# A change to a kernel

A Trainium2 kernel in raw Bass. Each change is traced through the code before it is run; then its result is given, and at the end why.

## The inputs

From the reference program:

~~~python
D_MODEL = 1024
BATCH = 1
SEQ = 256
DEPTH = 2
PLE_DIM = 256
DIFF_HEADS = 8
DIFF_HEAD_DIM = 64
DIFF_V_DIM = 2 * DIFF_HEAD_DIM
MLA_HEADS = 8
MLA_Q_RANK = 384
MLA_KV_RANK = 256
MLA_NOPE_DIM = 64
MLA_ROPE_DIM = 32
MLA_V_DIM = 64
ROPE_THETA = 10000.0
REL_BUCKETS = 32
REL_MAX_DIST = 128
DENSE_FF = 2816
N_EXPERTS = 8
TOP_K = 2
EXPERT_FF = 3584
EXPERT_BLOCK = 128
Q_BLOCK = 128
EPS = 1e-5
DEEPNORM_ALPHA = (2.0 * DEPTH) ** 0.25
DEEPNORM_BETA = (8.0 * DEPTH) ** -0.25
N_DENSE = (DEPTH + 1) // 2
N_MOE = DEPTH // 2
DIFF_Q_COLS = DIFF_HEADS * 2 * DIFF_HEAD_DIM
DIFF_K_COLS = DIFF_HEADS * 2 * DIFF_HEAD_DIM
DIFF_V_COLS = DIFF_HEADS * DIFF_V_DIM
GATE_COLS = 2 * D_MODEL
IN_SIZES = (DIFF_Q_COLS, DIFF_K_COLS, DIFF_V_COLS, MLA_Q_RANK, MLA_KV_RANK, MLA_ROPE_DIM, GATE_COLS)
IN_SPLIT_IDX = [sum(IN_SIZES[:j + 1]) for j in range(len(IN_SIZES) - 1)]
IN_COLS = sum(IN_SIZES)
GRID_W = 64
EPS_2 = 1e-6
A_HEADS = 8
A_KV_HEADS = 2
A_HEAD_DIM = 64
A_BLOCK = 128
def setup_inputs(seed=0):
    out = dict(first_inputs(seed))
    for name, value in second_inputs(seed + 1).items():
        if name != "x":
            out[name + "_2"] = value
    return out
def setup_inputs(seed=0):
    import zlib
    import numpy as np
    out = dict(_drawn_inputs(seed))
    spreads = {}
    factors = {'b_gate': 4.847,
     'diff_subln_g': 3.43,
     'mla_q_norm_g': 4.995,
     'mla_kv_norm_g': 7.088,
     'q_norm_g_2': 8.0,
     'k_norm_g_2': 8.0}
    for name, (base, spread) in spreads.items():
        noise = np.random.default_rng([zlib.crc32(name.encode()), seed]).standard_normal(out[name].shape)
        drawn = base * np.exp(spread * noise) if base else spread * noise
        out[name] = jnp.asarray(drawn.astype(out[name].dtype))
    for name, factor in factors.items():
        out[name] = (out[name] * factor).astype(out[name].dtype)
    return out
~~~

## The kernel

This version passes the check below. Parts that the changes do not touch are left out, as marked.

~~~python
import math
from contextlib import ExitStack
from dataclasses import dataclass
import concourse.bass as bass
from concourse import mybir
from concourse.alu_op_type import AluOpType as ALU
F32 = mybir.dt.float32
F32R = mybir.dt.float32r
I32 = mybir.dt.int32
I16 = mybir.dt.int16
ACT = mybir.ActivationFunctionType
AX = mybir.AxisListType
# ... lines 13 to 18 left out
ALL = slice(None)
# ... lines 20 to 41 left out
    def up(self, name, *keys, by=1):
        if name not in self.sems:
            self.sems[name] = self.new(name)
        self.n[name] = self.n.get(name, 0) + by
        for key in keys:
            self.found[key] = (self.sems[name], self.n[name])
        return self.sems[name], by
    def at(self, *key):
        if self.known is None:
            return None, 0
        return self.known[key]
    def counted(self):
        self.known, self.found, self.n = self.found, {}, {}
class Memory:
    def __init__(self, nc, ctx):
        self.nc, self.serial = nc, 0
        t = lambda name, shape, dt=F32, c=ctx, side=None: self.new(name, shape, dt, c, side)
        hl = lambda name, shape, c, side=None: (self.new(name + "h", shape, F32R, c, side),
                                                self.new(name + "l", shape, F32R, c, side))
        self.ps = [ctx.enter_context(nc.psum_tensor(f"ps{i}", [128, 1024], F32)) for i in range(4)]
# ... lines 62 to 65 left out
        self.xT = hl("xT", [128, 8, 256], ctx, "right")
        self.ident = t("ident", [128, 128])
# ... lines 68 to 140 left out
    def moe(self, t, hl, c):
        self.y1 = t("y", [128, 2, 1024], F32, c)
        with ExitStack() as c0:
            self.gate, self.mask = t("gate", [128, 2, 8], F32, c0), t("mask", [128, 2, 8], F32, c0)
# ... lines 145 to 151 stand in the diff
                self.pf1, self.pTe1, self.gE1, self.gP1 = self.ple(t, hl, c1)
                self.lgt, self.rv = t("lgt", [128, 2, 8], F32, c1), t("rv", [128, 8], F32, c1)
# ... lines 154 to 159 stand in the diff
            self.gm, self.odn = t("gm", [128, 4, 2, 512], F32, c0), t("odn", [128, 2, 8, 64], F32, c0)
            with ExitStack() as c1:
# ... lines 162 to 206 left out
    def __init__(self, stage, x, W, form, kt, n0, w, needs=()):
        self.stage, self.x, self.form, self.kt, self.n0, self.w, self.needs = stage, x, form, kt, n0, w, needs
# ... lines 209 to 213 left out
class Plan:
# ... lines 215 to 239 left out
    def mixer(self, i):
        a, m = self.a, self.m
        W = a["w_in"][i]
# ... lines 243 to 247 left out
        for cb in range(2):
# ... lines 249 to 286 left out
        for cb in (2, 3, 0, 1):
            job += self.gemm(("g", i, cb), "gate", m.xT, W, "a", 8, 3744 + 512 * cb, 512, xt)
        for cb in range(2):
# ... lines 290 to 306 left out
        for cb in range(2):
# ... lines 308 to 311 left out
        for cb in range(2):
# ... lines 313 to 316 left out
    def ffn(self, i):
# ... lines 318 to 320 left out
        for cb in range(2):
# ... lines 322 to 326 left out
        if i == 0:
            o += pg[0] + pg[1]
            for cb in range(6):
                for nm, W in (("w1", a["dense_w1"][0]), ("w3", a["dense_w3"][0])):
                    o += self.gemm((nm, cb), "ffn", m.xT, W, "b", 8, 512 * cb, min(512, 2816 - 512 * cb), xt)
            for cb in range(2):
                o += self.gemm(("w2", cb), "ffn", m.hT, a["dense_w2"][0], "a", 22, 512 * cb, 512,
                               [("hT", c) for c in range(6)])
# ... lines 335 to 366 stand in the diff
        o += [("rms", f"n{l}")]
        xt = [("xT", f"n{l}", 1)]
# ... lines 369 to 393 left out
        for cb in range(2):
            o += self.gemm(("od", l, cb), "merge2", m.obT3, a["w_o_dn_2"][l], "a", 4, 512 * cb, 512, [("odT", l)])
        o += [("mdT", l, 0), ("mdT", l, 1)]
        for cb in range(2):
# ... lines 398 to 434 left out
        for cb in range(6):
# ... lines 436 to 444 left out
class Engine:
    def __init__(self, k, e):
        self.e, self.p, self.m, self.a, self.c = e, k.plan, k.m, k.a, k.counts
        self.at = k.counts.at
        self.prev, self.next_unit, self.tiles = None, 0, 2
    def up(self, name, *keys):
        sem, by = self.c.up(name, *keys)
        self.prev = (sem, self.c.n[name])
        return sem, by
# ... lines 454 to 458 left out
    def psum(self, *key):
        return self.m.ps[self.p.slot[key]]
# ... lines 461 to 500 left out
        self.prev, self.next_unit = state
class Tensor(Engine):
# ... lines 503 to 511 left out
    def fill(self, key, *free):
        s = min((s for s in range(4) if s not in self.open), key=lambda s: self.used[s])
        self.touch(s)
        for f in self.free[s]:
            self.e.wait_ge(*self.at(*f))
        self.free[s] = free
        self.p.slot[key] = s
        return self.m.ps[s]
# ... lines 520 to 526 left out
    def do(self, step):
        what, a = step[0], step[1:]
# ... lines 529 to 580 left out
        elif what == "pT":
            self.e.wait_ge(*self.at("ld", "pf", a[0]))
            self.turned("ple", self.m.pf if a[0] == 0 else self.m.pf1, ("pT",) + a, 0, 2)
        elif what == "count":
# ... lines 585 to 592 stand in the diff
            self.scatter(*a)
        elif what == "ctr":
# ... lines 595 to 607 left out
        elif what in ("dd", "de", "kq", "gram", "qkT", "t0", "lq", "lu", "du", "s1", "s2"):
# ... lines 609 to 628 left out
        ps, (xh, xl) = self.psum(*g), G.x
# ... lines 630 to 646 left out
    def unit(self, g, j):
# ... lines 648 to 653 left out
        (xh, xl), kt, last = G.x, G.kt, j == len(G.units) - 1
# ... lines 655 to 658 left out
        ps = self.psum(*g)
# ... lines 660 to 693 left out
        else:
            tiles = reversed(range(self.tiles)) if G.form == "m" else range(2)
            if early:
# ... lines 697 to 706 left out
                tiles = ()
# ... lines 708 to 733 left out
        ps = self.fill(key, key)
# ... lines 735 to 742 left out
            self.tile("ln", self.m.hrm, tag, t, ("rms", tag, t, 0), ("rms", tag, t, 1))
        elif tag != "f1":
            self.tile("ln", self.m.x, tag, t, *([("ld", "x", t)] * 2 if tag == "x0" else [("ln", tag, t, c) for c in range(2)]))
    def tile(self, stage, src, tag, t, *ready):
        ps = self.fill(("xT", tag, t), ("xT", tag, t))
        self.awake(ps, {("n0", 0): 12, ("f20", 1): 3, ("f21", 1): 3}.get((tag, t), 0))
        for c in range(2):
            self.e.wait_ge(*self.at(*ready[c]))
            for k in range(4 * c, 4 * c + 4):
                ins = self.e.transpose(ps[:, k * 128:k * 128 + 128], src[:, t, k * 128:k * 128 + 128], self.m.ident[:, :])
            ins.then_inc(*self.up("turned_" + stage, ("full", "xT", tag, t, c)))
# ... lines 754 to 758 left out
        ps = self.fill(key, key)
# ... lines 760 to 765 left out
        e, m, key = self.e, self.m, ("far", i)
        ps = self.fill(key, ("bias", i))
# ... lines 768 to 780 left out
        e, m, ps = self.e, self.m, self.psum("far", i)
# ... lines 782 to 800 left out
        ps = self.fill(("ms", i, hp), ("ms", i, hp))
# ... lines 802 to 810 left out
        ps = self.fill(key, key)
# ... lines 812 to 818 left out
        ps = self.fill(("mp", i, hp), ("ob", i, hp))
# ... lines 820 to 832 left out
        ps = self.fill(("ds", i, h), ("ds", i, h))
# ... lines 834 to 841 left out
        ps = self.fill(("dv", i, h), ("oa", i, h))
# ... lines 843 to 849 left out
        ps = self.psum("dv", i, h)
# ... lines 851 to 856 left out
        ins = e.matmul(ps[:, 512:640], m.wT[:, b, 256:384], v(0), start=True, stop=True)
        ins.then_inc(*self.up("mm_diff", ("full", "dv", i, h)))
        self.close("dv", i, h)
    def counts(self):
# ... lines 861 to 867 stand in the diff
    def open_expert(self, g):
        G, u = self.p.gemms[g], self.p.unit[g, 0]
        ps, (xh, xl), w = self.fill(g, ("ev",) + g), G.x, G.w
# ... lines 871 to 878 left out
    def count_tokens(self):
        e, m = self.e, self.m
        ps = self.fill(("pos",), ("cnt",))
        e.wait_ge(*self.at("mask"))
        e.wait_ge(*self.at("ld", "tri"))
        e.matmul(ps[:, 0:8], m.tri[:, 0, :], m.mask[:, 0, :], start=True, stop=True)
        e.matmul(ps[:, 8:16], m.tri[:, 1, :], m.mask[:, 0, :], start=True, stop=False)
        e.matmul(ps[:, 8:16], m.tri[:, 0, :], m.mask[:, 1, :], start=False, stop=True)
# ... lines 887 to 905 stand in the diff
        for s in range(2):
            for q in range(2):
                o = s * 256 + q * 128
                ins = e.transpose(ps[:, o:o + 128], m.selg[:, q, s * 128:s * 128 + 128], m.ident[:, :])
        ins.then_inc(*self.up("turned_moe", ("full", "turn", ex)))
    def across(self, ex, cb):
        e, m = self.e, self.m
        ps = self.fill(("ac", ex, cb), ("hTe", ex, cb))
# ... lines 914 to 918 left out
        ins.then_inc(*self.up("turned_moe", ("full", "ac", ex, cb)))
    def scatter(self, ex, cb):
        e, m = self.e, self.m
        ps = self.fill(("sc", ex, cb), ("y", ex, cb))
        e.wait_ge(*self.at("selgT", ex))
        e.wait_ge(*self.at("ev", "e2", ex, cb))
# ... lines 925 to 931 left out
        key = ("ctr", l, j)
        ps = self.fill(key, key)
# ... lines 934 to 941 left out
        ps = self.fill(("gTq", l), ("gTq", l))
# ... lines 943 to 948 left out
        ps = self.fill(("gTk", l), ("gTk", l))
# ... lines 950 to 958 left out
        ps = self.fill(("gs", l, hp), ("gexp", l, hp))
# ... lines 960 to 967 left out
        ps = self.fill(("gp", l, hp), ("ob2", l, hp))
# ... lines 969 to 978 left out
        if what in ("dd", "de", "kq", "gram", "qkT"):
# ... lines 980 to 984 left out
    def delta_front(self, what, l, t=0, d=0):
        e, m = self.e, self.m
        key = (what, l, t, d) if what in ("de", "qkT") else (what, l, t) if what != "dd" else (what, l)
# ... lines 988 to 1044 left out
        key = (what,) + a
# ... lines 1046 to 1076 left out
        ps = self.fill(("u", l, step), ("u", l, step, 1))
# ... lines 1078 to 1094 left out
    def delta_scan(self, what, l, step, n):
        e, m, N = self.e, self.m, (l, step, n)
        first, S = step == 0 and n == 0, m.S[n % 2]
        rows = [slice(64 * (n ^ d), 64 * (n ^ d) + 64) for d in range(2)]
        half = lambda h: slice(64 * (h % 2), 64 * (h % 2) + 64)
# ... lines 1100 to 1129 left out
        ps = self.fill(("s2",) + N, ("S",) + N)
# ... lines 1131 to 1148 left out
def half(k):
# ... lines 1150 to 1152 left out
def bands(ps, n=2):
    return ps[:, :].rearrange("p (t n) -> p t n", t=n)
# ... lines 1155 to 1164 left out
class Scalar(Engine):
# ... lines 1166 to 1173 left out
    def high(self, stage, key, src, dst):
        self.e.wait_ge(*self.at("full", *key))
        self.e.activation(dst, src, ACT.Copy).then_inc(*self.up("hi_" + stage, ("hiT",) + key))
# ... lines 1177 to 1183 left out
    def do(self, step):
        e, m, what, a = self.e, self.m, step[0], step[1:]
# ... lines 1186 to 1236 left out
        elif what == "gates":
            c = slice(2 * a[1], 2 * a[1] + 2)
            e.wait_ge(*self.at("ev", "g", a[0], 2 * a[1] + 1))
            e.activation(m.g[:, c], m.g[:, c], ACT.Sigmoid).then_inc(*self.up("a_gate", ("gate",) + a))
# ... lines 1241 to 1248 left out
        elif what == "pT":
            dst = m.pTe if a[0] == 0 else m.pTe1
# ... lines 1251 to 1270 stand in the diff
                .then_inc(*self.up("a_moe", ("selgT", a[0])))
        elif what == "across":
# ... lines 1273 to 1275 left out
            e.activation(m.hTe[0][:, 4 * cb:4 * cb + 4, 0:n], bands(self.psum("ac", ex, cb), 4)[:, :, 0:n], ACT.Copy) \
                .then_inc(*self.up("a_moe", ("hiT", "hTe", ex, cb)))
# ... lines 1278 to 1311 left out
        elif what in ("dd", "de", "kq", "qkT", "t0", "lq", "du", "s2"):
# ... lines 1313 to 1330 left out
    def product(self, g, G):
# ... lines 1332 to 1340 left out
        ps = self.psum(*g)
# ... lines 1342 to 1344 left out
        if nm in ("q", "k"):
            dst = m.qT if nm == "q" else m.kT
# ... lines 1347 to 1350 left out
        elif nm in ("cq", "ck"):
            dst = m.cq if nm == "cq" else m.ck
# ... lines 1353 to 1363 left out
        elif nm == "w1":
            if g[1]:
                e.wait_ge(*self.at("ev", "w3", g[1] - 1))
            e.activation(m.sgm[:, 0:2 * G.w], ps[:, 0:2 * G.w], ACT.Sigmoid).then_inc(*self.up("a_ffn", ("sgm", g[1])))
        elif nm == "pp":
            gP = m.gP if g[1] == 0 else m.gP1
            e.activation(gP[:, :, g[2], :], bands(ps), ACT.Copy).then_inc(*self.up("a_ple", ("ev",) + g))
        elif nm == "pg":
            if g[2]:
                e.wait_ge(*self.at("py", g[1], 0))
            e.activation(m.gE[:, :, :], bands(ps), ACT.Sigmoid).then_inc(*self.up("a_ple", ("ev",) + g))
        elif nm == "pr":
            c, o = g[1], 8 if g[1] == 0 else 0
            if c == 0:
                e.activation(m.lgt[:, :, :], bands(ps)[:, :, 0:8], ACT.Copy).then_inc(*self.up("a_route", ("logits",)))
            else:
                e.wait_ge(*self.at("py", 1, c - 1))
            e.activation(m.gE1[:, :, o:THIRD], bands(ps)[:, :, o:THIRD], ACT.Sigmoid).then_inc(*self.up("a_ple", ("ev",) + g))
        elif nm == "e1":
            ex, cb = g[1:]
# ... lines 1384 to 1395 stand in the diff
            e.activation(m.cin[g[2] % 2][:, :, 2:258], bands(ps, 4), ACT.Copy).then_inc(*self.up("a_conv", ("ev",) + g))
        elif nm == "zb":
            zr, k = m.odn[:, :, :, :].rearrange("p t h n -> p t (h n)"), g[2]
            if k == 0:
                e.activation(m.bd[:, :, :], bands(ps)[:, :, 0:32], ACT.Copy).then_inc(*self.up("a_beta", ("bdv", g[1])))
# ... lines 1401 to 1404 left out
        elif nm == "gm":
            e.activation(m.gm[:, (g[2] + 2) % 4], bands(ps), ACT.Sigmoid).then_inc(*self.up("a_gate2", ("ev",) + g))
# ... lines 1407 to 1409 left out
        elif nm == "ka":
            pv = ps[:, :].rearrange("p (t h n) -> p t h n", t=2, n=64)
            e.activation(m.qk[:, :, 8:10, :], pv[:, :, 0:2, :], ACT.Copy)
            e.activation(m.va[:, :, :, :], pv[:, :, 2:4, :], ACT.Copy).then_inc(*self.up("a_grid", ("ev",) + g))
# ... lines 1414 to 1457 left out
    def heads(self, stage, key, dst, h0, hc, dk):
        self.e.wait_ge(*self.at("full", *key))
        self.e.activation(dst[:, h0:h0 + hc, :],
                          self.psum(*key)[0:dk, 0:hc * 256].rearrange("p (h n) -> p h n", h=hc), ACT.Copy) \
            .then_inc(*self.up("a_" + stage, key))
    def soft(self, stage, s, mx, sm, b, parts, ready, key, src=None):
        src = s[:, b] if src is None else src
# ... lines 1465 to 1470 left out
        ins.then_inc(*self.up("a_" + stage, key))
    def layernorm(self, tag):
# ... lines 1473 to 1477 left out
        self.root(("ln", tag, 1))
        if tag in JOINT.values():
            self.more()
        if tag != "f1":
            self.tile_high(tag, 1)
    def tile_high(self, tag, t):
        ps = bands(self.psum("xT", tag, t), 8)
        for c in range(2):
            k = slice(4 * c, 4 * c + 4)
            self.high("ln", ("xT", tag, t, c), ps[:, k, :], self.m.xT[0][:, k, t * 128:t * 128 + 128])
    def rms(self, tag):
        l = int(tag[-1])
        g = ("dn", l - 1) if tag[0] == "n" else ("wo2", l)
        if tag == "n0":
            for t in range(2):
# ... lines 1493 to 1560 left out
    def copy(self, full, key, dst, o, n, parts=0):
        src = self.psum(*full)[:, o:o + n]
# ... lines 1563 to 1565 left out
class Vector(Engine):
# ... lines 1567 to 1573 left out
    def low(self, stage, key, src, dst, sl, *keys):
        self.e.wait_ge(*self.at("hiT", *key))
        self.e.tensor_tensor(dst[1][sl], src, dst[0][sl].bitcast(F32), ALU.subtract) \
            .then_inc(*self.up("lo_" + stage, key, *keys))
    def rsqrt(self, key, dst, src, scale, eps, post=1.0):
# ... lines 1579 to 1586 left out
    def do(self, step):
        e, m, what, a = self.e, self.m, step[0], step[1:]
# ... lines 1589 to 1649 left out
        elif what == "pT":
            self.low("ple", ("pT",) + a, bands(self.psum("pT", *a), 4)[:, 0:2, :], m.pTe if a[0] == 0 else m.pTe1,
# ... lines 1652 to 1659 stand in the diff
        elif what == "route":
            self.route()
        elif what == "count":
# ... lines 1663 to 1680 stand in the diff
            self.low("moe", ("hTe", ex, cb), bands(self.psum("ac", ex, cb), 4)[:, :, 0:n], m.hTe,
                     (ALL, slice(4 * cb, 4 * cb + 4), slice(0, n)))
        elif what == "scatter" and a != (7, 1):
            yy = m.y1[:, :, 512 * a[1]:512 * a[1] + 512]
            e.wait_ge(*self.prev)
            e.wait_ge(*self.at("full", "sc", *a))
            e.tensor_tensor(yy, yy, bands(self.psum("sc", *a)), ALU.add).then_inc(*self.up("d_moe", ("y",) + a))
# ... lines 1688 to 1740 left out
        elif what in ("dd", "de", "gram", "M0", "lu", "dr", "du"):
            self.delta(what, *a)
        elif what in ("s1", "s2"):
# ... lines 1744 to 1795 left out
    def put_bias(self, i):
        e, m, ps = self.e, self.m, self.psum("far", i)
        e.wait_ge(*self.at("full", "bias", i))
        if i < 8:
            k = slice(16 * i, 16 * i + 16)
            dst = m.bias[:, :, :].rearrange("p h (a n) -> p h a n", a=3)[:, :, 0:3:2, k]
            src = bands(ps)[:, :, 0:256].rearrange("p a (n x h) -> p x h a n", x=2, h=8)
            mask = m.cmask[:, :].rearrange("p (a n) -> p a n", a=3)[:, 0:3:2, k].unsqueeze(1).broadcast_to([128, 8, 2, 16])
        else:
            k = slice(128 + 32 * (i - 8), 160 + 32 * (i - 8))
            dst = m.bias[:, :, k]
# ... lines 1807 to 1825 left out
        c1, c2 = 6.28125, 0.0019350051879882812
        c3 = 2 * math.pi - c1 - c2
        src = m.ang
# ... lines 1829 to 1848 left out
        for nm, dst, n, g, gn, o in (("cq", m.cq, 384, m.gq, "gq", 0), ("ck", m.ck, 256, m.gk, "gk", 2)):
# ... lines 1850 to 1887 left out
    def heads_out(self, stage, full, sm, ob, key):
# ... lines 1889 to 1892 left out
        for q in range(2):
            po = bands(self.psum(*full))[:, :, (1 - q) * 64:(1 - q) * 64 + 64]
            oo = ob[:, 1 - q, 128 * hp:128 * hp + 128].rearrange("p (m n) -> p m n", m=2)
            rb = sm[:, b, q::2].unsqueeze(2).broadcast_to([128, 2, 64])
# ... lines 1897 to 1953 left out
    def layernorm(self, tag):
# ... lines 1955 to 1961 left out
        for t in range(2):
# ... lines 1963 to 1968 left out
                e.tensor_tensor(yy, yy, bands(self.psum("sc", 7, 1))[:, t, :], ALU.add).then_inc(*self.up("d_moe", ("y", 7, 1)))
# ... lines 1970 to 1984 left out
            e.wait_ge(*self.at("sqrt", "ln", tag, t))
            e.reciprocal(r, r).then_inc(*self.up("d_ln"))
            e.wait_ge(*self.prev)
            for c in range(2):
                k = slice(512 * c, 512 * c + 512)
                e.scalar_tensor_tensor(x[:, t, k], y[:, t, k], r, b[:, k], ALU.mult, ALU.add) \
                    .then_inc(*self.up("d_ln", ("ln", tag, t), ("ln", tag, t, c)))
# ... lines 1992 to 1997 left out
    def add_tile(self, g, t):
        e, m = self.e, self.m
        xx, ps = (m.y0 if g[0] == "w2" else m.x)[:, t, 512:1024], bands(self.psum(*g))[:, t, :]
        e.wait_ge(*self.at("full", *g, t))
        keys = [("ev",) + g + (t,)] + ([("ev",) + g] if t else [])
        if g[0] == "wo":
            e.scalar_tensor_tensor(xx, xx, ALPHA, ps, ALU.mult, ALU.add).then_inc(*self.up("d_x", *keys))
        else:
            e.tensor_tensor(xx, xx, ps, ALU.add).then_inc(*self.up("d_x", *keys))
    def tile_low(self, tag, t):
        ps = bands(self.psum("xT", tag, t), 8)
        for c in range(2):
            k = slice(4 * c, 4 * c + 4)
            self.low("ln", ("xT", tag, t, c), ps[:, k, :], self.m.xT, (ALL, k, slice(t * 128, t * 128 + 128)),
                     *([("xT", tag, t)] if c else []))
    def product(self, g, G):
        e, m, nm = self.e, self.m, g[0]
        if g in JOINT:
            return
        if nm in ("q", "k", "v", "cq", "ck", "uq", "ukv", "pp", "pr", "e2", "dc", "gm", "qa", "ka"):
            return
        ps = self.psum(*g)
# ... lines 2020 to 2029 left out
        if nm == "g":
            for t in range(2):
                e.wait_ge(*self.at("ld", "g", *g[1:], t))
# ... lines 2033 to 2037 left out
        elif nm in ("bd", "od"):
            dst, gate = (m.m, m.g) if nm == "bd" else (m.md, m.gm)
# ... lines 2040 to 2055 left out
        elif nm in ("wo2", "dn"):
# ... lines 2057 to 2082 left out
            e.tensor_tensor(hh, bands(ps)[:, 0:self.tiles, :], hh, ALU.mult).then_inc(*self.up("d_moe", ("ev",) + g))
# ... lines 2084 to 2087 left out
            e.tensor_tensor(hh, bands(ps)[:, 0:self.tiles, :], hh, ALU.mult).then_inc(*self.up("d_moe", ("ev",) + g))
# ... lines 2089 to 2108 left out
    def rank(self):
        e, m = self.e, self.m
        e.wait_ge(*self.at("logits"))
        e.wait_ge(*self.at("ld", "rv"))
        rb = m.rv[:, :].unsqueeze(1).broadcast_to([128, 2, 8])
        wide = lambda x_: x_.unsqueeze(2).broadcast_to([128, 2, 8])
        for s in range(2):
            e.tensor_reduce(m.mm[:, s, :], m.lgt[:, :, :], AX.X, ALU.max).then_inc(*self.up("d_route"))
            e.wait_ge(*self.prev)
            e.tensor_tensor(m.ky[:, :, :], m.lgt[:, :, :], wide(m.mm[:, s, :]), ALU.is_equal).then_inc(*self.up("d_route"))
            e.wait_ge(*self.prev)
            e.tensor_tensor(m.ky[:, :, :], m.ky[:, :, :], rb, ALU.mult).then_inc(*self.up("d_route"))
            e.wait_ge(*self.prev)
            e.tensor_reduce(m.kx[:, :], m.ky[:, :, :], AX.X, ALU.max).then_inc(*self.up("d_route"))
            e.wait_ge(*self.prev)
            e.tensor_tensor(m.oh[:, s, :, :], rb, wide(m.kx[:, :]), ALU.is_equal).then_inc(*self.up("d_route"))
            e.wait_ge(*self.prev)
            if s == 0:
                e.scalar_tensor_tensor(m.lgt[:, :, :], m.oh[:, 0, :, :], -3.0e38, m.lgt[:, :, :], ALU.mult, ALU.add) \
                    .then_inc(*self.up("d_route"))
# ... lines 2129 to 2146 stand in the diff
        e.wait_ge(*self.prev)
        e.tensor_tensor(m.gate[:, :, :], m.oh[:, 0, :, :], m.oh[:, 1, :, :], ALU.add).then_inc(*self.up("d_route", ("routed",)))
    def count_tokens(self):
        e, m = self.e, self.m
        e.wait_ge(*self.at("full", "pos"))
        ps = self.psum("pos")
        e.tensor_copy(m.cnt[:, :], ps[0:1, 16:24])
        e.tensor_copy(m.pos[:, :, :], ps[:, 0:16].rearrange("p (t n) -> p t n", t=2)).then_inc(*self.up("d_route", ("cnt",)))
# ... lines 2155 to 2176 stand in the diff
    def rms(self, tag):
        e, m = self.e, self.m
# ... lines 2179 to 2204 left out
    def head_norm(self, sem, key, x3, n, g, sq, o, scale, post, done, first=()):
# ... lines 2206 to 2351 left out
        before = (l, step, 0) if n else (l, 0, 1)
# ... lines 2353 to 2369 left out
        ps = self.psum("s2", *N)
# ... lines 2371 to 2419 left out
class Pool(Engine):
# ... lines 2421 to 2423 left out
    def load(self, key, dst, src):
        n = len(self.landed)
        if n >= NLOAD:
            self.e.wait_ge(*self.landed[n - NLOAD])
        name = f"load{n % NLOAD}"
        self.e.dma_start(dst, src).then_inc(*self.c.up(name, ("ld",) + key, by=16))
        self.landed.append((self.c.sems[name], self.c.n[name]))
    def rows(self, key, dst, src, n):
# ... lines 2432 to 2443 left out
    def do(self, step):
        e, m, w, what, a = self.e, self.m, self.a, step[0], step[1:]
# ... lines 2446 to 2467 left out
        elif what == "mT" and a[1] == 1:
            i = a[0]
            e.wait_ge(*self.at("full", "mT", i, 1))
            self.load(("pf", i), (m.pf if i == 0 else m.pf1)[:, :, :], w["p"][i].rearrange("a (t p) d -> p (a t) d", p=128))
            if i == 0:
                self.rows(("fg", 0), m.fg[:, :], w["ln_ffn_g"][0:1, :], 1024)
                self.rows(("fb", 0), m.fb[:, :], w["ln_ffn_b"][0:1, :], 1024)
            else:
# ... lines 2476 to 2487 stand in the diff
            e.wait_ge(*self.at("full", "e2", 7, 1))
            self.rows(("gn", "n0"), m.gn[:, :], w["norm_mix_g_2"][0:1, :], 1024)
# ... lines 2490 to 2496 left out
        elif what == "cstart":
            l = a[0]
            e.wait_ge(*self.at("xT", f"n{l}", 1))
# ... lines 2500 to 2523 left out
        elif what == "zn":
# ... lines 2525 to 2527 left out
            e.wait_ge(*self.at("ld", "ng", l))
# ... lines 2529 to 2537 left out
        elif what == "kd":
# ... lines 2539 to 2542 left out
            e.tensor_tensor(heads(m.kd[d][:, :]), heads(m.qkv[:, 1, t, :]),
                            m.dsm[:, 2, t, 8 * d:8 * d + 8].unsqueeze(2).broadcast_to([128, 8, 64]), ALU.mult) \
                .then_inc(*self.up("p_delta", ("kd",) + a))
        elif what == "fstart":
# ... lines 2547 to 2552 stand in the diff
        self.rows(("gk", i), m.gk[:, :], w["mla_kv_norm_g"][i:i + 1, :], 256)
    def delta_decayed(self, l, t, d):
# ... lines 2555 to 2576 left out
class Sync(Engine):
# ... lines 2578 to 2580 left out
    def run(self):
# ... lines 2582 to 2586 left out
        for u, (_, _, kc, _, w) in enumerate(p.units):
# ... lines 2588 to 2591 left out
            e.dma_start(m.raw[u % NRAW][:, 0:kc * w], src).then_inc(*self.c.up(f"raw{u % NRAW}", ("raw", u), by=16))
        e.wait_ge(*self.at("ev", "dn", 1, 0))
        for t in range(2):
            e.wait_ge(*self.at("ev", "dn", 1, 1, t))
            e.dma_start(self.out[0, t * 128:t * 128 + 128, :], m.x[:, t, :]).then_inc(*self.c.up("result", ("result",), by=16))
# ... lines 2597 to 2604 left out
def program(nc, a, out):
    with ExitStack() as ctx:
        m = Memory(nc, ctx)
# ... lines 2608 to 2613 stand in the diff
        k.counts.counted()
        block = ctx.enter_context(nc.Block())
# ... lines 2616 to 2631 left out
def laid_out(units):
    import numpy as np
    rows = [W[k0 * 128:(k0 + kc) * 128, n0:n0 + w].reshape(kc, 128, w).transpose(1, 0, 2).reshape(-1)
# ... lines 2635 to 2643 left out
def constants():
# ... lines 2645 to 2651 left out
    pos = np.arange(256)
    row, col = (pos // 64).astype(f), (pos % 64).astype(f)
# ... lines 2654 to 2657 left out
    for low in (True, False):
# ... lines 2659 to 2667 left out
    step = np.tile(np.eye(32) - np.eye(32, k=1), (1, 4)).astype(f)
    own = np.zeros((128, 5), f)
    own[:, 0:4] = np.arange(128)[:, None] // 32 == np.arange(4)[None, :]
# ... lines 2671 to 2676 stand in the diff
    import numpy as np
    arrays, a = {}, {}
    again = {"positions_q": np.asarray(inputs["positions"]).reshape(2, 128).T,
# ... lines 2680 to 2700 left out
~~~

## The check

Each version is built for the chip and then run in the instruction-level simulator with its race detector on. The run must end, and the outputs must be finite and agree with the reference within bounds. A version can fail by a data race, a semaphore race, a deadlock, NaN or inf, wrong values, a read of memory that it has not written, or a refusal by the build. The simulator fills memory that was never written with NaN and refuses most reads of bytes that still belong to an earlier tile. The race detector takes semaphore waits and drains, with what follows from them, as order. Queue order serves between TensorE's matmuls and transposes, except in the row-tile case below; on another engine it does not order a compute instruction's write after an earlier compute instruction's read, whatever the distance. It also counts as data races, when nothing orders them, two engines on one PSUM bank and 32-partition quadrant, reads included; two matmuls from different row tiles of one tiling mode into one bank and quadrant; and two Pool instructions in which different Q7 cores both read or both write the same 16 partitions, the cores being counted from each operand's start partition. A wait on an engine's compute instruction covers its earlier compute instructions. Most reads of SBUF or PSUM bytes last written under another tensor's name are refused, padding included.

## Change 1, to the kernel above

~~~diff
--- before.py
+++ after.py
@@ -145,7 +145,10 @@
             self.pos, self.cnt = t("pos", [128, 2, 8], F32, c0), t("cnt", [1, 8], I32, c0)
             with ExitStack() as c1:
                 self.fg1, self.fb1 = t("fg", [128, 1024], F32, c1), t("fb", [128, 1024], F32, c1)
-            self.xs, self.iota = hl("xs", [128, 2, 1024], c0), t("iota", [128, 256], I16, c0)
+            self.xg, self.yg = t("xg", [128, 2, 1024], F32, c0), t("yg", [128, 2, 1024], F32, c0)
+            self.iota, self.idx = t("iota", [128, 256], I16, c0), t("idx", [128, 2], I32, c0)
+            self.row, self.gz = t("row", [128, 2, 2], I32, c0), t("gz", [128, 2, 2], F32, c0)
+            self.tokf, self.tok = t("tokf", [128, 2, 2], F32, c0), t("tok", [128, 2, 2], F32R, c0)
             self.sel, self.selg = t("sel", [128, 2, 256], F32R, c0), t("selg", [128, 2, 256], F32, c0)
             self.selgT = t("selgT", [128, 2, 256], F32, c0)
             with ExitStack() as c1:
@@ -154,6 +157,8 @@
                 self.ky, self.oh = t("ky", [128, 2, 8], F32, c1), t("oh", [128, 2, 2, 8], F32, c1)
                 self.mm, self.kx = t("mm", [128, 2, 2], F32, c1), t("kx", [128, 2], F32, c1)
                 self.g12, self.tri = t("g12", [128, 3, 2], F32, c1), t("tri", [128, 2, 128], F32, c1)
+                self.ri, self.rf = t("ri", [128, 4, 8], F32, c1), t("rf", [128, 3, 2], F32, c1)
+                self.off7 = t("off7", [128, 2, 2], F32, c1)
             self.hTe, self.hb = hl("hTe", [128, 28, 256], c0), t("hb", [128, 2, 2, 512], F32, c0)
     def second(self, t, hl, c):
         with ExitStack() as c0:
@@ -335,32 +340,39 @@
         else:
             W = a["w_route_gate"]
             pr = [self.gemm(("pr", c), "route", m.xT, W, "a", 8, THIRD * c, THIRD, xt) for c in range(3)]
-            o += [("rows",)] + pr[0] + [("rank",)] + pr[1][0:1] + [("count",)] + pr[1][1:2] + [("route",)] + pr[2][0:1]
-            o += [("counts",)] + pr[2][1:2] + [("gather", 0)]
+            o += [("rows",)] + pr[0] + [("rank",)] + pr[1][0:1] + [("count",), ("select", 0)] + pr[1][1:2]
+            o += [("index", 0), ("places",), ("route",)] + pr[2][0:1] + [("counts",)] + pr[2][1:2] + [("lift", 0)]
             self.moe()
         o += [("ln", f"f{i}")]
     def moe(self):
         a, m, o = self.a, self.m, self.order
         for ex in range(8):
             W1, W3, W2 = a["expert_w1"][0, ex], a["expert_w3"][0, ex], a["expert_w2"][0, ex]
-            xg = [("xg", ex, half, d0) for half in range(2) for d0 in (0, 4)]
+            xg = [("xT", f"e{ex}", 0)]
             o += [("gains",)] if ex == 7 else []
-            o += [("begin", ex), ("turn", ex)]
+            o += [("begin", ex), ("upper", ex)] + ([("turn", ex)] if ex == 7 else [])
             for cb in range(7):
                 o += self.gemm(("e1", ex, cb), "moe", m.xT, W1, "m", 8, 512 * cb, 512, xg)
                 if cb > 0:
                     o += [("across", ex, cb - 1)]
                 o += self.gemm(("e3", ex, cb), "moe", m.xT, W3, "m", 8, 512 * cb, 512, xg)
-                if cb == 5 and ex < 7:
+                if cb == 1 and ex < 7:
                     o += [("select", ex + 1)]
+                if cb == 2 and ex < 7:
+                    o += [("index", ex + 1)]
+                if ex == 7 and cb in (1, 3):
+                    o += [("fetch", cb // 2)]
+                if ex == 7 and cb in (2, 4):
+                    o += [("combine", cb // 2 - 1)]
             if ex < 7:
-                o += [("gather", ex + 1), ("across", ex, 6)]
+                o += [("lift", ex + 1), ("across", ex, 6)]
             e2 = [self.gemm(("e2", ex, cb), "moe", m.hTe, W2, "m", 28, 512 * cb, 512, [("hTe", ex, c) for c in range(7)])
                   for cb in range(2)]
-            n = 3 if ex == 7 else 7
-            if ex == 7:
-                o += e2[0][0:1] + [("across", 7, 6)]
-            o += e2[0][ex == 7:] + e2[1][0:n] + [("scatter", ex, 0)] + e2[1][n:] + [("scatter", ex, 1), ("finish", ex)]
+            if ex < 7:
+                o += e2[0] + e2[1] + [("finish", ex)]
+            else:
+                o += e2[0][0:1] + [("across", 7, 6)] + e2[0][1:] + e2[1][0:3] + [("scatter", 7, 0)] + e2[1][3:]
+                o += [("scatter", 7, 1), ("finish", 7)]
     def mixer2(self, l):
         a, m, o = self.a, self.m, self.order
         W = a["w_in_2"][l]
@@ -585,8 +597,13 @@
             self.count_tokens()
         elif what == "counts":
             self.counts()
-        elif what == "gather":
-            self.gather(*a)
+        elif what == "index":
+            self.index(*a)
+        elif what == "lift":
+            ex = a[0]
+            self.tile("moe", self.m.xg, f"e{ex}", 0, ("xg", ex, 0), ("xg", ex, 0))
+        elif what == "upper":
+            self.upper(*a)
         elif what == "across":
             self.across(*a)
         elif what == "scatter":
@@ -861,7 +878,8 @@
         self.e.wait_ge(*self.at("cnt"))
         self.count = [self.e.value_load(self.m.cnt[0:1, ex:ex + 1], min_val=0, max_val=256) for ex in range(8)]
     def expert(self, ex, j0, j1):
-        self.turn(ex)
+        if ex == 7:
+            self.turn(ex)
         self.opened = ("e1", ex, 0)
         self.open_expert(self.opened)
         super().expert(ex, j0, j1)
@@ -887,19 +905,29 @@
         e.matmul(ps[0:1, 16:24], m.tri[:, 1, 0:1], m.mask[:, 0, :], start=True, stop=False)
         ins = e.matmul(ps[0:1, 16:24], m.tri[:, 1, 0:1], m.mask[:, 1, :], start=False, stop=True)
         ins.then_inc(*self.up("mm_route", ("full", "pos")))
-    def gather(self, ex):
-        e, m = self.e, self.m
+    def index(self, ex):
+        e, m, key = self.e, self.m, ("idx", ex)
+        ps = self.fill(key, key)
         e.wait_ge(*self.at("sel", ex))
-        for half in range(2):
-            for d0 in (0, 4):
-                key = ("xg", ex, half, d0)
-                ps = self.fill(key, key)
-                for d in range(4):
-                    for q in range(2):
-                        ins = e.matmul(ps[:, d * 256:d * 256 + 256],
-                                       m.xs[half][:, q, (d0 + d) * 128:(d0 + d + 1) * 128], m.sel[:, q, :],
-                                       start=(q == 0), stop=(q == 1))
-                ins.then_inc(*self.up("mm_moe", ("full",) + key))
+        if ex == 0:
+            e.wait_ge(*self.at("tok"))
+        for h in range(2):
+            for q in range(2):
+                ins = e.matmul(ps[:, 2 * h:2 * h + 2], m.sel[:, q, 128 * h:128 * h + 128], m.tok[:, q, :], start=(q == 0), stop=(q == 1))
+        ins.then_inc(*self.up("mm_route", ("full",) + key))
+    def upper(self, ex):
+        e, m, tag = self.e, self.m, f"u{ex}"
+        ps = self.fill(("xT", tag, 1), ("xT", tag, 1))
+        if self.tiles == 1:
+            for c in range(2):
+                e.nop().then_inc(*self.up("turned_moe", ("full", "xT", tag, 1, c)))
+            return
+        e.wait_ge(*self.at("xg", ex, 1))
+        for c in range(2):
+            for k in range(4 * c, 4 * c + 4):
+                ins = e.transpose(ps[:, k * 128:k * 128 + 128], m.xg[:, 1, k * 128:k * 128 + 128], m.ident[:, :])
+            ins.then_inc(*self.up("turned_moe", ("full", "xT", tag, 1, c)))
+        e.wait_ge(*self.at("xT", tag, 1))
     def turn(self, ex):
         e, m = self.e, self.m
         ps = self.fill(("turn", ex), ("selgT", ex))
@@ -1251,20 +1279,18 @@
             self.high("ple", ("pT",) + a, bands(self.psum("pT", *a), 4)[:, 0:2, :], dst[0][:, :, :])
         elif what == "route":
             e.wait_ge(*self.at("g12"))
-            e.activation(m.g12[:, 0, :], m.g12[:, 0, :], ACT.Exp).then_inc(*self.up("a_route", ("gexp",)))
-        elif what == "rows":
-            for t in range(2):
-                e.wait_ge(*self.at("ln", "m1", t))
-            e.activation(m.xs[0][:, :, :], m.x[:, :, :], ACT.Copy).then_inc(*self.up("a_route", ("xsh",)))
+            e.activation(m.g12[:, 1:3, :], m.g12[:, 1:3, :], ACT.Sigmoid).then_inc(*self.up("a_route", ("g12s",)))
         elif what == "counts":
             e.wait_ge(*self.at("cnt"))
             self.count = [e.value_load(m.cnt[0:1, ex:ex + 1], min_val=0, max_val=256) for ex in range(8)]
-        elif what == "gather":
-            for d0 in (0, 4):
-                key = ("xg", a[0], 0, d0)
-                e.wait_ge(*self.at("full", *key))
-                e.activation(m.xT[0][:, d0:d0 + 4, :], bands(self.psum(*key), 4), ACT.Copy) \
-                    .then_inc(*self.up("a_moe", key))
+        elif what == "lift":
+            self.tile_high(f"e{a[0]}", 0)
+        elif what == "upper":
+            if self.tiles == 2:
+                self.tile_high(f"u{a[0]}", 1)
+            else:
+                for c in range(2):
+                    e.nop().then_inc(*self.up("hi_ln", ("hiT", "xT", f"u{a[0]}", 1, c)))
         elif what == "turn":
             e.wait_ge(*self.at("full", "turn", a[0]))
             e.activation(m.selgT[:, :, :], bands(self.psum("turn", a[0]), 4)[:, 0:2, :], ACT.Copy) \
@@ -1384,12 +1410,16 @@
             if cb > 1:
                 e.wait_ge(*self.at("full", "ac", ex, cb - 2))
             elif ex:
-                e.wait_ge(*self.at("full", "sc", ex - 1, cb))
+                e.wait_ge(*self.at("stored", ex - 1, cb))
             e.activation(m.hb[:, cb % 2, 0:self.tiles, :], bands(ps)[:, 0:self.tiles, :], ACT.Sigmoid) \
                 .then_inc(*self.up("a_moe", ("hbs", ex, cb)))
         elif nm == "e2":
-            e.activation(m.hb[:, g[2], 0:self.tiles, :], bands(ps)[:, 0:self.tiles, :], ACT.Copy) \
-                .then_inc(*self.up("a_moe", ("ev",) + g))
+            ex, cb, n = g[1], g[2], self.tiles
+            e.activation(m.hb[:, cb, 0:n, :], bands(ps)[:, 0:n, :], ACT.Copy).then_inc(*self.up("a_moe", ("ev",) + g))
+            if ex < 7:
+                rows = self.a["yd"][256 * ex:256 * ex + 128 * n, 512 * cb:512 * cb + 512].rearrange("(s p) n -> p s n", p=128)
+                e.wait_ge(*self.prev)
+                e.dma_start(rows, m.hb[:, cb, 0:n, :]).then_inc(*self.c.up(f"stored{cb}", ("stored", ex, cb), by=16))
         elif nm == "dc":
             if g[2] == 2:
                 e.wait_ge(*self.at("tap", g[1], 0))
@@ -1652,8 +1682,6 @@
                      (ALL, ALL, ALL))
         elif what == "bog":
             self.branch_gate(("bo", a[0], 1))
-        elif what == "rows":
-            self.rows_low()
         elif what == "rank":
             self.rank()
             self.gated(0)
@@ -1663,18 +1691,32 @@
             self.count_tokens()
         elif what == "counts":
             self.gated(1)
-            self.select(0)
         elif what == "select":
             self.select(a[0])
-        elif what == "gather":
+        elif what == "index":
+            ex = a[0]
+            if ex:
+                for h in range(2):
+                    e.wait_ge(*self.at("xg", ex - 1, h))
+            e.wait_ge(*self.at("full", "idx", ex))
+            e.tensor_copy(m.idx[:, :], self.psum("idx", ex)[:, 0:4:2]).then_inc(*self.up("d_moe", ("idx", ex)))
+        elif what == "places":
+            self.places()
+        elif what == "lift":
             if a[0] == 0:
                 self.gated(2)
-            for d0 in (0, 4):
-                key = ("xg", a[0], 1, d0)
-                e.wait_ge(*self.at("full", *key))
-                e.tensor_copy(m.xT[1][:, d0:d0 + 4, :], bands(self.psum(*key), 4)).then_inc(*self.up("d_moe", key))
+            self.tile_low(f"e{a[0]}", 0)
             if a[0] == 0:
                 self.counts()
+        elif what == "upper":
+            if self.tiles == 2:
+                self.tile_low(f"u{a[0]}", 1)
+            else:
+                for c in range(2):
+                    tag = f"u{a[0]}"
+                    e.nop().then_inc(*self.up("lo_ln", ("xT", tag, 1, c), *([("xT", tag, 1)] if c else [])))
+        elif what == "combine":
+            self.combine(*a)
         elif what == "across":
             ex, cb = a
             n = 128 * self.tiles
@@ -2129,18 +2171,47 @@
                 e.wait_ge(*self.prev)
         e.tensor_tensor(m.mask[:, :, :], m.oh[:, 0, :, :], m.oh[:, 1, :, :], ALU.add) \
             .then_inc(*self.up("d_route", ("mask",)))
-        e.tensor_tensor(m.g12[:, 0, :], m.mm[:, 1, :], m.mm[:, 0, :], ALU.subtract) \
-            .then_inc(*self.up("d_route", ("g12",)))
+        for s in range(2):
+            ins = e.tensor_tensor(m.g12[:, 1 + s, :], m.mm[:, s, :], m.mm[:, 1 - s, :], ALU.subtract)
+        ins.then_inc(*self.up("d_route", ("g12",)))
+        e.wait_ge(*self.at("ld", "tok"))
+        e.tensor_copy(m.tok[:, :, :], m.tokf[:, :, :]).then_inc(*self.up("d_route", ("tok",)))
+    def places(self):
+        e, m = self.e, self.m
+        rb = m.rv[:, :].unsqueeze(1).broadcast_to([128, 2, 8])
+        ri, pair = m.ri[:, :, :].rearrange("p (s t) n -> p s t n", s=2), m.rf[:, 0:2, :]
+        last = m.oh[:, :, :, 7]
+        e.wait_ge(*self.prev)
+        e.scalar_tensor_tensor(m.ky[:, :, :], rb, -256.0, m.pos[:, :, :], ALU.mult, ALU.add).then_inc(*self.up("d_route"))
+        e.wait_ge(*self.prev)
+        for s in range(2):
+            ins = e.tensor_tensor(ri[:, s], m.oh[:, s, :, :], m.ky[:, :, :], ALU.mult)
+        ins.then_inc(*self.up("d_route"))
+        e.wait_ge(*self.prev)
+        e.reduce_sum(pair, ri, AX.X).then_inc(*self.up("d_route"))
+        e.wait_ge(*self.prev)
+        e.tensor_tensor(m.rf[:, 2, :], m.rf[:, 1, :], m.rf[:, 0, :], ALU.subtract)
+        e.tensor_scalar(m.off7[:, :, :], last, -1.0, 1.0, ALU.mult, ALU.add).then_inc(*self.up("d_route"))
+        e.wait_ge(*self.prev)
+        e.tensor_tensor(m.ri[:, 0, 0:2], last[:, 0, :], m.rf[:, 2, :], ALU.mult)
+        e.tensor_tensor(m.ri[:, 0, 2:4], last[:, 1, :], m.rf[:, 2, :], ALU.mult).then_inc(*self.up("d_route"))
+        e.wait_ge(*self.prev)
+        e.tensor_tensor(m.rf[:, 0, :], m.rf[:, 0, :], m.ri[:, 0, 0:2], ALU.add)
+        e.tensor_tensor(m.rf[:, 1, :], m.rf[:, 1, :], m.ri[:, 0, 2:4], ALU.subtract).then_inc(*self.up("d_route"))
+        e.wait_ge(*self.prev)
+        e.tensor_scalar(m.row[:, :, :], pair, 2048.0, None, ALU.add).then_inc(*self.up("d_route", ("row",)))
+    def combine(self, t):
+        e, m, y = self.e, self.m, self.m.y1[:, t, :]
+        for s in range(2):
+            e.wait_ge(*self.at("yg", t, s))
+            e.wait_ge(*self.prev)
+            e.scalar_tensor_tensor(y, m.yg[:, s, :], m.gz[:, s, t:t + 1], y, ALU.mult, ALU.add) \
+                .then_inc(*self.up("d_moe", ("combined", t)))
     def route(self):
         e, m = self.e, self.m
         wide = lambda x_: x_.unsqueeze(2).broadcast_to([128, 2, 8])
-        e.wait_ge(*self.at("gexp"))
-        e.tensor_scalar(m.g12[:, 1, :], m.g12[:, 0, :], 1.0, None, ALU.add).then_inc(*self.up("d_route"))
-        e.wait_ge(*self.prev)
-        e.reciprocal(m.g12[:, 1, :], m.g12[:, 1, :]).then_inc(*self.up("d_route"))
-        e.wait_ge(*self.prev)
-        e.tensor_tensor(m.g12[:, 2, :], m.g12[:, 0, :], m.g12[:, 1, :], ALU.mult).then_inc(*self.up("d_route"))
-        e.wait_ge(*self.prev)
+        e.wait_ge(*self.at("g12s"))
+        e.tensor_tensor(m.gz[:, :, :], m.g12[:, 1:3, :], m.off7[:, :, :], ALU.mult)
         for s in range(2):
             ins = e.tensor_tensor(m.oh[:, s, :, :], m.oh[:, s, :, :], wide(m.g12[:, 1 + s, :]), ALU.mult)
         ins.then_inc(*self.up("d_route"))
@@ -2155,22 +2226,17 @@
     def counts(self):
         self.e.wait_ge(*self.at("cnt"))
         self.count = [self.e.value_load(self.m.cnt[0:1, ex:ex + 1], min_val=0, max_val=256) for ex in range(8)]
-    def rows_low(self):
-        e, m = self.e, self.m
-        e.wait_ge(*self.at("xsh"))
-        e.tensor_tensor(m.xs[1][:, :, :], m.x[:, :, :], m.xs[0][:, :, :].bitcast(F32), ALU.subtract) \
-            .then_inc(*self.up("d_route"))
     def select(self, ex):
         e, m = self.e, self.m
         if ex == 0:
             e.wait_ge(*self.prev)
             e.wait_ge(*self.at("ld", "iota"))
         else:
-            e.wait_ge(*self.at("full", "turn", ex - 1))
-            e.wait_ge(*self.at("full", "xg", ex - 1, 1, 4))
+            e.wait_ge(*self.at("full", "idx", ex - 1))
         for t in range(2):
-            e.tensor_scalar(m.selg[:, t, :], m.iota[:, :], m.pos[:, t, ex:ex + 1], m.gate[:, t, ex:ex + 1], ALU.is_equal,
-                            ALU.mult)
+            if ex == 7:
+                e.tensor_scalar(m.selg[:, t, :], m.iota[:, :], m.pos[:, t, ex:ex + 1], m.gate[:, t, ex:ex + 1], ALU.is_equal,
+                                ALU.mult)
             ins = e.tensor_scalar(m.sel[:, t, :], m.iota[:, :], m.pos[:, t, ex:ex + 1], m.mask[:, t, ex:ex + 1],
                                   ALU.is_equal, ALU.mult)
         ins.then_inc(*self.up("d_moe", ("sel", ex)))
@@ -2476,12 +2542,36 @@
                 self.rows(("rv",), m.rv[:, :], w["c_rev"], 8)
                 self.load(("tri",), m.tri[:, :, :], w["c_tri"])
                 self.rows(("iota",), m.iota[:, :], w["c_iota"], 256)
+                self.load(("tok",), m.tokf[:, :, :], w["c_tok"])
         elif what == "ln" and a[0] == "f0":
             e.wait_ge(*self.at("ln", "f0", 1))
             self.latent_rows(1)
+        elif what == "rows":
+            for t in range(2):
+                e.wait_ge(*self.at("ln", "m1", t))
+                self.load(("xd", t), w["xd"][128 * t:128 * t + 128, :], m.x[:, t, :])
+        elif what == "index":
+            ex = a[0]
+            e.wait_ge(*self.at("idx", ex))
+            if ex == 0:
+                for t in range(2):
+                    e.wait_ge(*self.at("ld", "xd", t))
+            else:
+                e.wait_ge(*self.at("full", "xT", f"u{ex - 1}", 1, 1))
+            for h in range(2):
+                self.taken(f"xg{h}", ("xg", ex, h), m.xg[:, h, :], w["xd"], m.idx[:, h:h + 1])
+        elif what == "fetch":
+            t = a[0]
+            if t:
+                e.wait_ge(*self.at("combined", 0))
+            else:
+                e.wait_ge(*self.at("row"))
+                for cb in range(2):
+                    e.wait_ge(*self.at("stored", 6, cb))
+            for s in range(2):
+                self.taken(f"yg{s}", ("yg", t, s), m.yg[:, s, :], w["yd"], m.row[:, s, t:t + 1])
         elif what == "gains":
-            for half in range(2):
-                e.wait_ge(*self.at("xg", 7, half, 4))
+            e.wait_ge(*self.at("full", "xT", "u7", 1, 1))
             self.rows(("fg", 1), m.fg1[:, :], w["ln_ffn_g"][1:2, :], 1024)
             self.rows(("fb", 1), m.fb1[:, :], w["ln_ffn_b"][1:2, :], 1024)
         elif what == "rms" and a[0] == "n0":
@@ -2547,6 +2637,9 @@
             l = a[0]
             e.wait_ge(*self.at("xT", f"f2{l}", 1))
             self.load(("cwf", l), m.cwf[:, :, :], w["ffn_conv_w_2"][l])
+    def taken(self, name, key, dst, src, index):
+        self.e.indirect_dma_start(dst, None, src, bass.IndirectOffsetOnAxis(ap=index, axis=0)) \
+            .then_inc(*self.c.up(name, key, by=16))
     def latent_rows(self, i):
         m, w = self.m, self.a
         self.rows(("gq", i), m.gq[:, :], w["mla_q_norm_g"][i:i + 1, :], 384)
@@ -2608,6 +2701,8 @@
         plan = Plan(a, m)
         size = sum(128 * kc * w for _, _, kc, _, w in plan.units)
         a["units"] = nc.dram_tensor("in_units_dram", (size,), F32, kind="ExternalInput").ap()
+        a["xd"] = nc.dram_tensor("rows_x", (256, 1024), F32, kind="Internal").ap()
+        a["yd"] = nc.dram_tensor("rows_y", (2048, 1024), F32, kind="Internal").ap()
         k = Kernel(plan, m, a, out, Counts(lambda n: ctx.enter_context(nc.semaphore(n))))
         for engine in (Tensor, Scalar, Vector, Pool, Sync):
             engine(k, Dry()).run()
@@ -2671,6 +2766,7 @@
     own[:, 4] = np.tile([-2] + thresholds()[1:], 4)
     return {"c_step": step, "c_own": own, "c_ident": np.eye(128, dtype=f), "c_invf": invf[None], "c_cmask": cm,
             "c_rev": np.arange(8, 0, -1).astype(f)[None], "c_grid": np.ascontiguousarray(grid),
+            "c_tok": np.stack([np.stack([np.arange(128) + 128 * t] * 2, 1) for t in range(2)], 1).astype(f),
             "c_tri": np.ascontiguousarray(tri), "c_iota": np.arange(256, dtype=np.int16)[None],
             "c_dn": np.ascontiguousarray(dn)}
 def prepare(nc, inputs):
~~~

### Trace

1. Hunks in order.
 - Memory: `xs` (16 KiB) becomes `xg` and `yg` (8 KiB each). Small `idx`, `row`, `gz`, `tokf`, `tok` join scope c0; `ri`, `rf`, `off7` join c1.
 - Plan: `gather` becomes `select`/`index`/`lift`/`upper`. Experts 0 to 6 lose `scatter`; expert 7 gains `fetch` and `combine`.
 - Tensor: `index` matmul, `lift` and `upper` transposes, nops when `tiles == 1`; `turn` only for 7.
 - Scalar: sigmoid gates, `tile_high`, store of `hb` to `yd` on `stored0/1`.
 - Vector: `idx` copy, `places`, `combine`, new `route`, `select` waits changed.
 - Pool: `xd` stores, row gathers on `xg0/1` and `yg0/1`, new wait in `gains`.
 - Program and constants: DRAM `rows_x`, `rows_y`, `c_tok`.

2. Space. The 16 KiB of `xs` is replaced by 8 + 8 KiB. The small tensors new in c0 hold 8 + 16 + 16 + 16 + 16 = 72 bytes, those new in c1 128 + 24 + 16 = 168 bytes. Growth is small.

3. Index values. `sel` is one-hot over the slot, `tok` holds the token number twice, so `ps[:, 2h:2h+2]` is the token for slot 128h+p, or 0 for an empty slot. Values up to 255 are small integers, and an empty slot gathers row 0, in bounds. Does the second group's `start` hurt the first in the same bank? Group h=0 has ended; by the Trainium skill's PSUM page a first matmul clears bits, not data. Closed.

4. `places`. `ky = rb * -256 + pos` with `rb = 8 - ex`, so the row less 2048 is 256·ex + pos - 2048; `row` adds 2048. When slot 0 is expert 7, `rf[0]` gains (row1 - row0) and becomes row1; slot 1 is symmetrical. `off7` then zeroes that weight in `gz`, so only rows of experts 0 to 6 are read. Positions stay below the count, hence within the 128·n rows stored. Each dependent pair has `e.wait_ge(*self.prev)` between; `off7` and the reads of `oh` precede the last such wait, so `route` may overwrite `oh`. Closed.

5. Gates. `g12[:, 1]` = m0 - m1 and `g12[:, 2]` = m1 - m0, then sigmoid: the two-way softmax. Scalar waits `g12`, Vector waits `g12s`. Closed.

6. `sel` reuse: `select(ex)` waits `full idx ex-1`, after PE read `sel`. `selg` is now written only for 7; `turn(7)` follows `index(7)` on PE, which waited `("sel", 7)`. `gate` is read in `select(7)` long after `route`; chains through PE's and Scalar's waits on later Vector work order it. Closed.

7. `xT` overwrites. `lift(ex+1)` transposes stand after the last e3 matmul of ex on PE; `high` waits `full`, which covers those matmuls. `upper` is later still, and PE waits `at("xT", tag, 1)` before the branch's units. What `open_expert` reads is left out (871 to 878); the verdict does not rest on it.

8. Branch counts. With two tiles `upper` raises `turned_moe`, `hi_ln` and `lo_ln` twice each; with one tile the nops raise the same names twice each. Equal. The Trainium skill's PSUM page warns that an increment on a nop is no completion signal. Does one guard something? Pool's `index(ex)` waits `full xT u{ex-1} 1 1`, but it also waits `idx ex`, a Vector instruction after `tile_low` of `e{ex-1}`, which followed the transposes of `xg[:, 0]`. Those reads are ordered either way.

9. Stores. `hb` is written, `wait_ge(*self.prev)`, then the DMA on `stored{cb}`. Expert ex+1 waits `stored, ex, cb` before reusing `hb` slots 0 and 1, and hence before the next DMA on that semaphore. `fetch(0)` waits `stored 6` on both, and Scalar's earlier waits order experts 0 to 5. Closed.

10. `yg`. fetch 0 at cb 1, combine 0 at cb 2, fetch 1 at cb 3 after `combined 0`, combine 1 at cb 4. Each `yg{s}` reaches 16 and then 32, the second issued only after the first was waited. The accumulation into `y` waits `prev` each time. Closed.

11. `xg` gathers, by trip. ex=0: Pool waits `idx 0` and both `xd` stores, then gathers h=0 on `xg0` and h=1 on `xg1`. Middle trip, ex=3: Vector `index(3)` waits `("xg", 2, 0)` and `("xg", 2, 1)` before overwriting `idx`, and Pool waits `idx 3`. So both gathers of expert 2 are known complete before gather 3, whether or not PE used the upper half. Last, ex=7: no `index(8)` exists. Who waits for `("xg", 7, 1)`?

12. Candidates. `lift(7)` passes `("xg", ex, 0), ("xg", ex, 0)`: half 0 only. `upper(7)` has `e.wait_ge(*self.at("xg", ex, 1))`, but only after `if self.tiles == 1: ... return`. With one tile PE issues nops and returns. Scalar's and Vector's one-tile paths wait for nothing of it. No other printed line waits for that key, and the key is new with this change.

13. Does anything reuse those bytes? `fg1` and `fb1` are allocated in an inner c1 that closes immediately before `xg` is allocated, so `xg` takes the same place: `fg1` is 4096 bytes under `xg[:, 0]`, `fb1` 4096 bytes under `xg[:, 1]`. The removed `gains` wait on both halves of `xg 7`, guarding the old `xs`, fits this overlay. Now `gains` waits only `full xT u7 1 1`, then loads both rows.

14. One-tile trip of expert 7. Gather (7,1) is issued in expert 6 at cb 2. PE's nop raises `turned_moe` without having waited on `xg1`. Pool passes `gains` and issues `self.rows(("fb", 1), ...)` onto bytes that the gather writes. Could Pool's queue order them? The Trainium skill's DMA page says two DMAs through the same engine or queue are not ordered; only the completion semaphore orders them. `load`'s own throttle waits only on the `load` semaphores, so `xg1` is not covered. Two writes stand unordered, however early the gather lands in practice.

15. Is one tile taken for expert 7? 256 tokens × 2 choices over 8 experts average 64 per expert, and `tiles` is 1 or 2 tiles of 128 slots. The selecting line is left out, but a count above 128 is needed for the second tile, twice the average. One tile is the likely path. With two tiles PE waits `xg (7,1)` and the transposes precede the nop's counterpart, so the fault would not show.

16. Remaining places. `tokf` is loaded beside `iota` and before `tok` is copied under `("ld", "tok")`; PE waits `tok` at ex 0. The gather operands are SBUF `[128, 1]` int32 indices on Pool, legal for indirect DMA. `fill` for `idx` frees on the Vector copy; no cycle appears: the new waits point to an earlier step or to the same one, except that `gains` waits for the later `upper`, which needs nothing that Pool issues after that wait.

17. Weighing. Values and counts trace correctly; the lone fault found is the unwaited `("xg", 7, 1)` gather against the `fb1` load into the same bytes, on the one-tile path that expert 7 most likely takes. The forecast is a data race between these two DMA writes; the main doubt is expert 7's actual count.

Verdict before the run: it fails with a data race (chance of passing: 20 in 100).

### Result

The version failed with a semaphore race.

~~~text
SemaphoreRace: DVE (I-7847) waits for semaphore $124 hi_ln >= 17, which can be met by Activation (I-2522) (incremented it to 17) and also by Activation (I-2703) (incremented it to 19), Activation (I-2704) (incremented it to 20): on hardware the wait may pass after either.
~~~

## Trying a fix

The first 16 `hi_ln` counts belong to `embed` and three earlier layernorms, four each. `lift` of expert 0 then makes 17 (I-2522) and 18, and `upper` makes 19 and 20. DVE's I-7847 is thus `tile_low` waiting for 17; I-2703 and I-2704 are the added Scalar nops. A sequencer nop does not wait for the activations before it, so it may count before 17 lands. A repair must put each nop after the increments that waits count. `tile_high`'s own last count serves on Scalar. The added Vector nops have the same slip on `lo_ln`, as do PE's on `turned_moe`, where `turn(7)` is the latest increment. `gains` also needs `("xg", 7, 1)`, since PE's one-tile nop follows no wait for that gather (steps 13 and 14).

~~~diff
--- before.py
+++ after.py
@@ -920,4 +920,6 @@
         ps = self.fill(("xT", tag, 1), ("xT", tag, 1))
         if self.tiles == 1:
+            last = ("turn", ex) if ex == 7 else ("xT", f"e{ex}", 0, 1)
+            e.wait_ge(*self.at("full", *last))
             for c in range(2):
                 e.nop().then_inc(*self.up("turned_moe", ("full", "xT", tag, 1, c)))
@@ -1290,4 +1292,5 @@
                 self.tile_high(f"u{a[0]}", 1)
             else:
+                e.wait_ge(*self.at("hiT", "xT", f"e{a[0]}", 0, 1))
                 for c in range(2):
                     e.nop().then_inc(*self.up("hi_ln", ("hiT", "xT", f"u{a[0]}", 1, c)))
@@ -1713,4 +1716,5 @@
                 self.tile_low(f"u{a[0]}", 1)
             else:
+                e.wait_ge(*self.at("xT", f"e{a[0]}", 0))
                 for c in range(2):
                     tag = f"u{a[0]}"
@@ -2573,4 +2577,5 @@
         elif what == "gains":
             e.wait_ge(*self.at("full", "xT", "u7", 1, 1))
+            e.wait_ge(*self.at("xg", 7, 1))
             self.rows(("fg", 1), m.fg1[:, :], w["ln_ffn_g"][1:2, :], 1024)
             self.rows(("fb", 1), m.fb1[:, :], w["ln_ffn_b"][1:2, :], 1024)
~~~

Each nop now follows its own engine's last counted increment, so it cannot satisfy an earlier wait on `hi_ln`, `lo_ln` or `turned_moe`. The waits name work already issued, so they add no cycle, and no count or space changes. `gains` loads only after both gathers of expert 7 landed. The main doubt is a second fault that the first hid, for instance in left-out branch code or in the DRAM stores and fetches. Chance of passing: 69 in 100.

The patched version passed the check.

The run confirms the simulator's order (not run on a chip): the patch cures the fault. One-tile nops now wait for their own engine's earlier copies, subtractions or transposes. The four hunks were run only together. The message names `hi_ln` alone, and only the Scalar hunk orders the nops that raise it, so whether the PE and Vector nops raced as well is not shown. "last counted increment" is false for PE in experts 1 to 6: `("across", ex, 6)` follows `lift`. e2's `hTe` needs likely cover it, but the lines in which PE waits for needs are left out; a wait on that transpose would settle it. The try's "must" is too strict: a nop ordered after the wait itself would be safe too.

## Why change 1 failed

An increment that a wait did not count is safe when it is ordered after the wait or after the increments that the wait counted; these nops had neither order. The Trainium skill's PSUM page gives the reason: a nop's increment can fire while earlier engine work is in flight.

Before the change `gather` raised `a_moe` from engine copies. If the wait passes early, `low` subtracts bytes of `xT[0]` that the activation may not have written yet, so a chip can compute wrong values; how often was not measured.

The trace in hindsight. Step 8 went wrong. It noted that "the nops raise the same names twice each", wrote "Equal", and cited the warning about nops. It then tested only Pool's wait on `turned_moe` and never asked which waits on `hi_ln` for `lift` the nops could satisfy. The printed line `self.up("hi_ln", ("hiT", "xT", f"u{a[0]}", 1, c))` beside `self.high("ln", ...)` in `tile_high` showed it. The step's chain through `tile_low` also ran over that unsound wait. The reads of `xg[:, 0]` are ordered nevertheless, since `idx` waits for PE's `index` matmul, which follows those transposes.

Step 12 came near, saying that Scalar's one-tile path waits for nothing of `("xg", ex, 1)`, but followed only that gather.

Step 7 leaned on the same kind of wait: Scalar's `full` for `lift` is a wait on `turned_moe`, which PE's one-tile nops raise too. Whether a left-out wait in `open_expert` orders those nops is not printed. The wait on `at("xT", tag, 1)` stands on the two-tile path only.

Step 17's "lone fault found" therefore missed the one reported. Its own fault, the gather of `("xg", 7, 1)` against the `fb1` load, was not reported in the first run. It stood in that version if `fb1` lies under `xg[:, 1]`, as step 13 infers: on the one-tile path no printed line waited for that gather. The patched version adds the wait in `gains`, so its pass does not show whether the checker would have reported the fault.

To carry over. Where a nop raises a semaphore that engine instructions also raise, as here to balance a branch, check every wait on that semaphore for earlier engine instructions: a nop's increment need not follow their completion, so equal totals do not make the wait sound. The nop is safe when it is ordered after the wait, or after the increments that the wait counts.
